# Attention score bias and row maximum: bias tables built on GpSimd, fused add-and-max on VectorE, first heads reordered

A Trainium2 kernel in raw Bass, reviewed for correctness before it was run.

## The reference

~~~python
import math
import jax, jax.numpy as jnp
from jax import lax
import numpy as np
D_MODEL = 1024
BATCH = 1
SEQ = 512
DEPTH = 2
DEC_BATCH = 8
DEC_SEQ = 8
PAST_LEN = 1024
PAGE_SIZE = 128
N_A = DEPTH // 2
N_B = DEPTH - N_A
D_RNN = D_MODEL
LRU_BW = 256
LRU_BLOCKS = D_RNN // LRU_BW
CONV_W = 4
LRU_C = 8.0
HEAD_DIM = 64
N_HEADS = D_MODEL // HEAD_DIM
N_KV = max(1, N_HEADS // 8)
GROUP = N_HEADS // N_KV
WINDOW = 128
D_FF = ((8 * D_MODEL // 3 + 127) // 128) * 128
EPS = 1e-6
NEG = -1e30
kernel_name = 'yoco_hawk_swa_sink_alibi_decoder'
def rms_norm(x, g):
    xf = x.astype(jnp.float32)
    y = xf * lax.rsqrt(jnp.mean(xf * xf, axis=-1, keepdims=True) + EPS)
    return (y * g.astype(jnp.float32)).astype(x.dtype)
def swiglu(x, w_gu, w_down):
    gu = x @ w_gu
    return (jax.nn.silu(gu[..., :D_FF]) * gu[..., D_FF:]) @ w_down
def alibi_slopes():
    return jnp.exp2(-8.0 * jnp.arange(1, N_HEADS + 1, dtype=jnp.float32) / N_HEADS)
def causal_conv(x, prefix, w, b):
    xe = jnp.concatenate([prefix.astype(x.dtype), x], axis=1)
    t = x.shape[1]
    y = b + sum(xe[:, k:k + t] * w[k] for k in range(CONV_W))
    return y, xe[:, xe.shape[1] - (CONV_W - 1):]
def block_diag(x, w, b):
    xb = x.reshape(x.shape[:-1] + (LRU_BLOCKS, LRU_BW))
    y = jnp.einsum('btnc,ncd->btnd', xb, w.astype(jnp.float32))
    return y.reshape(x.shape) + b.astype(jnp.float32)
def rg_lru(x, h0, w_a, b_a, w_x, b_x, lam):
    xf = x.astype(jnp.float32)
    r = jax.nn.sigmoid(block_diag(xf, w_a, b_a))
    i = jax.nn.sigmoid(block_diag(xf, w_x, b_x))
    log_a = -LRU_C * r * jax.nn.softplus(-lam.astype(jnp.float32))
    a = jnp.exp(log_a)
    u = jnp.sqrt(-jnp.expm1(2.0 * log_a)) * (i * xf)
    u = u.at[:, 0].add(a[:, 0] * h0.astype(jnp.float32))
    def combine(left, right):
        al, bl = left
        ar, br = right
        return al * ar, ar * bl + br
    _, h = lax.associative_scan(combine, (a, u), axis=1)
    return h, h[:, -1]
def recurrent_block(x, h0, buf0, w_in, conv_w, conv_b, w_a, b_a, w_x, b_x, lam, w_out):
    proj = x @ w_in
    gate, xr = proj[..., :D_RNN], proj[..., D_RNN:]
    xc, buf = causal_conv(xr, buf0, conv_w, conv_b)
    h, h_last = rg_lru(xc, h0, w_a, b_a, w_x, b_x, lam)
    y = (h.astype(x.dtype) * jax.nn.gelu(gate)) @ w_out
    return y, h_last.astype(x.dtype), buf
def window_attention(q, k, v, q_pos, k_pos, sinks):
    b, n, tq = q.shape[:3]
    qg = q.reshape(b, n, tq, N_KV, GROUP, HEAD_DIM)
    s = jnp.einsum('bnqkgd,bnskd->bnkgqs', qg, k).astype(jnp.float32) * (HEAD_DIM ** -0.5)
    diff = q_pos[:, :, None] - k_pos[:, None, :]
    valid = (diff >= 0) & (diff < WINDOW) & (k_pos[:, None, :] >= 0)
    slopes = alibi_slopes().reshape(N_KV, GROUP)
    bias = -slopes[None, :, :, None, None] * diff.astype(jnp.float32)[:, None, None]
    s = jnp.where(valid[:, None, None], s + bias, NEG)
    sink = sinks.astype(jnp.float32).reshape(N_KV, GROUP)[:, :, None, None]
    m = jnp.maximum(jnp.max(s, axis=-1, keepdims=True), sink)
    p = jnp.exp(s - m)
    p = p / (jnp.sum(p, axis=-1, keepdims=True) + jnp.exp(sink - m))
    o = jnp.einsum('bnkgqs,bnskd->bnqkgd', p.astype(v.dtype), v)
    return o.reshape(b, n, tq, N_HEADS * HEAD_DIM)
def prompt_window_attention(q, k, v, sinks):
    b, t = q.shape[:2]
    nb = t // WINDOW
    qb = q.reshape(b, nb, WINDOW, N_HEADS, HEAD_DIM)
    def band(z):
        zb = z.reshape(b, nb, WINDOW, N_KV, HEAD_DIM)
        prev = jnp.concatenate([jnp.zeros_like(zb[:, :1]), zb[:, :-1]], axis=1)
        return jnp.concatenate([prev, zb], axis=2)
    start = jnp.arange(nb, dtype=jnp.int32)[:, None] * WINDOW
    q_pos = start + jnp.arange(WINDOW, dtype=jnp.int32)[None]
    k_pos = start - WINDOW + jnp.arange(2 * WINDOW, dtype=jnp.int32)[None]
    o = window_attention(qb, band(k), band(v), q_pos, k_pos, sinks)
    return o.reshape(b, t, N_HEADS * HEAD_DIM)
def sample_window_attention(q, k_all, v_all, sinks):
    b, tq = q.shape[:2]
    tk = k_all.shape[1]
    q_pos = PAST_LEN + jnp.arange(tq, dtype=jnp.int32)
    k_pos = PAST_LEN + tq - tk + jnp.arange(tk, dtype=jnp.int32)
    o = window_attention(q.reshape(b, 1, tq, N_HEADS, HEAD_DIM), k_all[:, None], v_all[:, None],
                         q_pos[None], k_pos[None], sinks)
    return o.reshape(b, tq, N_HEADS * HEAD_DIM)
def trunk(x, rg_h0, rg_buf0, cache_k, cache_v, p):
    rg_h, rg_buf = [], []
    k_att = v_att = new_k = new_v = None
    for l in range(DEPTH):
        x = x + 0.5 * swiglu(rms_norm(x, p['ffn1_norm'][l]), p['ffn1_w_gu'][l], p['ffn1_w_down'][l])
        hn = rms_norm(x, p['mix_norm'][l])
        if l < N_A:
            y, hl, bl = recurrent_block(hn, rg_h0[l], rg_buf0[l], p['rg_w_in'][l], p['rg_conv_w'][l],
                                        p['rg_conv_b'][l], p['rg_w_a'][l], p['rg_b_a'][l], p['rg_w_x'][l],
                                        p['rg_b_x'][l], p['rg_lambda'][l], p['rg_w_out'][l])
            rg_h.append(hl)
            rg_buf.append(bl)
        else:
            j = l - N_A
            q = hn @ p['attn_w_q'][j]
            if cache_k is None:
                o = prompt_window_attention(q, k_att, v_att, p['attn_sinks'][j])
            else:
                o = sample_window_attention(q, k_att, v_att, p['attn_sinks'][j])
            y = o @ p['attn_w_o'][j]
        x = x + y
        x = x + 0.5 * swiglu(rms_norm(x, p['ffn2_norm'][l]), p['ffn2_w_gu'][l], p['ffn2_w_down'][l])
        if l == N_A - 1:
            b, t = x.shape[:2]
            kv = rms_norm(x, p['kv_norm']) @ p['w_kv']
            k = kv[..., :N_KV * HEAD_DIM].reshape(b, t, N_KV, HEAD_DIM)
            v = kv[..., N_KV * HEAD_DIM:].reshape(b, t, N_KV, HEAD_DIM)
            if cache_k is None:
                wb = min(WINDOW, t)
                k_att, v_att = k, v
            else:
                wb = cache_k.shape[1]
                k_att = jnp.concatenate([cache_k.astype(k.dtype), k], axis=1)
                v_att = jnp.concatenate([cache_v.astype(v.dtype), v], axis=1)
            new_k = k_att[:, k_att.shape[1] - wb:]
            new_v = v_att[:, v_att.shape[1] - wb:]
    y = rms_norm(x, p['final_norm'])
    return y, jnp.stack(rg_h), jnp.stack(rg_buf), new_k, new_v
def setup_inputs(seed: int = 0) -> dict:
    key = jax.random.key(seed)
    ks = iter(jax.random.split(key, 40))
    f32 = jnp.float32
    def nrm(shape, scale):
        return jax.random.normal(next(ks), shape, f32) * scale
    win_buf = min(WINDOW, PAST_LEN)
    a0 = jax.random.uniform(next(ks), (N_A, D_RNN), f32, 0.9, 0.999)
    s0 = a0 ** (1.0 / LRU_C)
    lam = jnp.log(s0) - jnp.log1p(-s0)
    return {
        'x_prompt': nrm((BATCH, SEQ, D_MODEL), 1.0),
        'x_sample': nrm((DEC_BATCH, DEC_SEQ, D_MODEL), 1.0),
        'state_rg_h': nrm((N_A, DEC_BATCH, D_RNN), 0.5),
        'state_rg_conv': nrm((N_A, DEC_BATCH, CONV_W - 1, D_RNN), 1.0),
        'cache_k': nrm((DEC_BATCH, win_buf, N_KV, HEAD_DIM), 1.0),
        'cache_v': nrm((DEC_BATCH, win_buf, N_KV, HEAD_DIM), 1.0),
        'ffn1_norm': 1.0 + nrm((DEPTH, D_MODEL), 0.01),
        'ffn1_w_gu': nrm((DEPTH, D_MODEL, 2 * D_FF), D_MODEL ** -0.5),
        'ffn1_w_down': nrm((DEPTH, D_FF, D_MODEL), D_FF ** -0.5),
        'mix_norm': 1.0 + nrm((DEPTH, D_MODEL), 0.01),
        'ffn2_norm': 1.0 + nrm((DEPTH, D_MODEL), 0.01),
        'ffn2_w_gu': nrm((DEPTH, D_MODEL, 2 * D_FF), D_MODEL ** -0.5),
        'ffn2_w_down': nrm((DEPTH, D_FF, D_MODEL), D_FF ** -0.5),
        'rg_w_in': nrm((N_A, D_MODEL, 2 * D_RNN), D_MODEL ** -0.5),
        'rg_conv_w': nrm((N_A, CONV_W, D_RNN), CONV_W ** -0.5),
        'rg_conv_b': nrm((N_A, D_RNN), 0.01),
        'rg_w_a': nrm((N_A, LRU_BLOCKS, LRU_BW, LRU_BW), LRU_BW ** -0.5),
        'rg_b_a': nrm((N_A, D_RNN), 0.01),
        'rg_w_x': nrm((N_A, LRU_BLOCKS, LRU_BW, LRU_BW), LRU_BW ** -0.5),
        'rg_b_x': nrm((N_A, D_RNN), 0.01),
        'rg_lambda': lam,
        'rg_w_out': nrm((N_A, D_RNN, D_MODEL), D_RNN ** -0.5),
        'kv_norm': 1.0 + nrm((D_MODEL,), 0.01),
        'w_kv': nrm((D_MODEL, 2 * N_KV * HEAD_DIM), D_MODEL ** -0.5),
        'attn_w_q': nrm((N_B, D_MODEL, N_HEADS * HEAD_DIM), D_MODEL ** -0.5),
        'attn_sinks': nrm((N_B, N_HEADS), 1.0),
        'attn_w_o': nrm((N_B, N_HEADS * HEAD_DIM, D_MODEL), (N_HEADS * HEAD_DIM) ** -0.5),
        'final_norm': 1.0 + nrm((D_MODEL,), 0.01),
    }
def reference(x_prompt, x_sample, state_rg_h, state_rg_conv, cache_k, cache_v,
              ffn1_norm, ffn1_w_gu, ffn1_w_down, mix_norm, ffn2_norm, ffn2_w_gu, ffn2_w_down,
              rg_w_in, rg_conv_w, rg_conv_b, rg_w_a, rg_b_a, rg_w_x, rg_b_x, rg_lambda, rg_w_out,
              kv_norm, w_kv, attn_w_q, attn_sinks, attn_w_o, final_norm):
    p = dict(ffn1_norm=ffn1_norm, ffn1_w_gu=ffn1_w_gu, ffn1_w_down=ffn1_w_down, mix_norm=mix_norm,
             ffn2_norm=ffn2_norm, ffn2_w_gu=ffn2_w_gu, ffn2_w_down=ffn2_w_down,
             rg_w_in=rg_w_in, rg_conv_w=rg_conv_w, rg_conv_b=rg_conv_b, rg_w_a=rg_w_a, rg_b_a=rg_b_a,
             rg_w_x=rg_w_x, rg_b_x=rg_b_x, rg_lambda=rg_lambda, rg_w_out=rg_w_out,
             kv_norm=kv_norm, w_kv=w_kv, attn_w_q=attn_w_q, attn_sinks=attn_sinks, attn_w_o=attn_w_o,
             final_norm=final_norm)
    b = x_prompt.shape[0]
    h0 = jnp.zeros((N_A, b, D_RNN), x_prompt.dtype)
    buf0 = jnp.zeros((N_A, b, CONV_W - 1, D_RNN), x_prompt.dtype)
    y_prompt, p_h, p_conv, p_k, p_v = trunk(x_prompt, h0, buf0, None, None, p)
    y_sample, s_h, s_conv, s_k, s_v = trunk(x_sample, state_rg_h, state_rg_conv, cache_k, cache_v, p)
    return (y_prompt, y_sample, p_h, p_conv, p_k, p_v, s_h, s_conv, s_k, s_v)
_drawn_inputs = setup_inputs
def setup_inputs(seed=0):
    import zlib
    import numpy as np
    out = dict(_drawn_inputs(seed))
    spreads = {}
    factors = {'ffn1_norm': 8.0,
     'mix_norm': 16.37,
     'ffn2_norm': 27.992,
     'rg_b_a': 40.622,
     'rg_b_x': 35.471,
     'kv_norm': 127.086,
     'final_norm': 200.0,
     'rg_conv_b': 4.651,
     'attn_sinks': 64.0}
    for name, (base, spread) in spreads.items():
        noise = np.random.default_rng([zlib.crc32(name.encode()), seed]).standard_normal(out[name].shape)
        drawn = base * np.exp(spread * noise) if base else spread * noise
        out[name] = __import__('jax').numpy.asarray(drawn.astype(out[name].dtype))
    for name, factor in factors.items():
        out[name] = (out[name] * factor).astype(out[name].dtype)
    return out
~~~

## The kernel before

This version passed the check below.

Parts that the change does not touch are left out, as marked.

~~~python
from contextlib import ExitStack
import concourse.bass as bass
from concourse import mybir
F32 = mybir.dt.float32
F32R = mybir.dt.float32r
ALU = mybir.AluOpType
ACT = mybir.ActivationFunctionType
AX_X = mybir.AxisListType.X
P = 128
D_MODEL, SEQ, DEC_BATCH, DEC_SEQ = 1024, 512, 8, 8
NS = DEC_BATCH * DEC_SEQ
NT = SEQ + NS
KD = D_MODEL // P
FT = 22
HF = FT // 2
CONV_W = 4
HEAD_DIM, N_HEADS, N_KV = 64, 16, 2
WINDOW = 128
NBLK = SEQ // WINDOW
NKEY = WINDOW + NS
EPS = 1e-6
PRE = CONV_W - 1
SEG = PRE + DEC_SEQ
NE = PRE + SEQ + DEC_BATCH * SEG
NP = NE - PRE
S0 = SEQ + PRE
NSTATE = 1 + PRE + DEC_BATCH * (1 + PRE)
FIRST = 2 * P
(V_F1A, V_F1B, V_MA, V_MB, V_F2A, V_F2B, V_KV, V_FIN,
 V_CW, V_CB, V_BA, V_BX, V_LAM, N_VEC) = (0, 1, 2, 3, 4, 5, 6, 7, 8, 12, 13, 14, 15, 16)
GU_JOBS, DN_JOBS = 2 * HF, KD
N_FFN = 2 * (GU_JOBS + DN_JOBS)
# ... lines 33 to 67 left out
def build(nc, A):
    base, KT, ACT_JOBS = plan()
    NJ = len(KT)
    act_jobs = set(ACT_JOBS)
    CH = HF * P
    with ExitStack() as ctx:
        def sb(name, shape, dt=F32):
            return ctx.enter_context(nc.sbuf_tensor(name, shape, dt))
        def sem(name):
            return ctx.enter_context(nc.semaphore(name))
# ... lines 78 to 85 left out
        rstd = sb("rstd", [P, NT])
        ssum = sb("ssum", [P, NT])
        sq = sb("sq", [P, 2, NT])
        std = sq[:, 0, :]
# ... lines 90 to 92 left out
        eps = sb("eps_sb", [P, 1])
        sinks = sb("sinks_sb", [P, N_HEADS + 1])
        AR = 12700
        arena = sb("arena", [P, AR])
        ps = ctx.enter_context(nc.psum_tensor("ps", [P, 8, 512], F32))
# ... lines 98 to 105 left out
        up_t = take(2 * NT).rearrange("p (a n) -> p a n", a=2)
        hid = take(2 * NT).rearrange("p (a n) -> p a n", a=2)
        first_sq = arena[:, 0:KD * NT].rearrange("p (m n) -> p m n", m=KD)
        at[0] = 0
        xe = take(2 * NE).rearrange("p (a n) -> p a n", a=2)
        xc = take(4 * NP).rearrange("p (a n) -> p a n", a=4)
        rr = take(2 * NP).rearrange("p (a n) -> p a n", a=2)
        ii = take(2 * NP).rearrange("p (a n) -> p a n", a=2)
        tt = take(2 * NP).rearrange("p (a n) -> p a n", a=2)
        tmp = take(2 * NP).rearrange("p (a n) -> p a n", a=2)
        hh = take(2 * NP).rearrange("p (a n) -> p a n", a=2)
        gate = take(2 * NT).rearrange("p (a n) -> p a n", a=2)
        st_in = take(KD * DEC_BATCH * (1 + PRE)).rearrange("p (m s) -> p m s", m=KD)
        st_out = take(KD * NSTATE).rearrange("p (m s) -> p m s", m=KD)
        lam = take(8 * KD).rearrange("p (a m) -> p a m", a=8)
        decay = lam[:, 6, :]
        ndecay = lam[:, 7, :]
        at[0] = 8 * NT
        kdup = take(N_KV * NT).rearrange("p (g n) -> p g n", g=N_KV)
        v_tok = take((NBLK + 1) * P).rearrange("p (b n) -> p b n", b=NBLK + 1)
        v_t = take(NT)
        vkeep = at[0]
        at[0] = 0
        q_p = take(KD * SEQ).rearrange("p (m n) -> p m n", m=KD)
        q_s = take(8 * NS).rearrange("p (b n) -> p b n", b=DEC_BATCH)
        assert at[0] <= 8 * NT
        at[0] = vkeep - NT
        dist = take(2 * WINDOW)
        bias_c = take(WINDOW)
        bias_n = take(DEC_BATCH * NS).rearrange("p (b n) -> p b n", b=DEC_BATCH)
        kc = take(DEC_BATCH * WINDOW).rearrange("p (b n) -> p b n", b=DEC_BATCH)
        vc = take(DEC_BATCH * P).rearrange("p (b n) -> p b n", b=DEC_BATCH)
        small = take(64)
        prob = [take(4 * 256), take(4 * 256)]
        pt = [take(7 * P), sq.rearrange("p a n -> p (a n)")[:, 0:7 * P]]
        s_s = q_p[:, 0:3, :].rearrange("p m n -> p (m n)").rearrange("p (b n) -> p b n", b=DEC_BATCH)
        ptc = q_p[:, 3:5, :].rearrange("p m n -> p (m n)").rearrange("p (b n) -> p b n", b=DEC_BATCH)
        ptn = q_p[:, 5:7, :].rearrange("p m n -> p (m n)").rearrange("p (b n) -> p b n", b=DEC_BATCH)
        neg_max, row_sum, sink_exp, inv_den = (small[:, 8 * i:8 * i + 8] for i in range(4))
        x_loaded = [sem(f"x_loaded{m}") for m in range(KD)]
        params_loaded = sem("params_loaded")
        consts_loaded = sem("consts_loaded")
        misc_loaded = sem("misc_loaded")
        state_loaded = sem("state_loaded")
        att_loaded = sem("att_loaded")
        raw_landed = [sem(f"raw_landed{i}") for i in range(4)]
        stored = sem("stored")
        side_stored = sem("side_stored")
        first_landed = sem("first_landed")
        first_hi_made = sem("first_hi_made")
        first_lo_made = sem("first_lo_made")
        hi_made = sem("hi_made")
        lo_made = sem("lo_made")
        job_done = sem("job_done")
        dve_evac = sem("dve_evac")
        act_evac = sem("act_evac")
        xs_hi_made = sem("xs_hi_made")
        xs_ready = sem("xs_ready")
        sq_made = sem("sq_made")
        ss_added = sem("ss_added")
        first_sum_012 = sem("first_sum_012")
        first_sq_made = sem("first_sq_made")
        first_added = sem("first_added")
        stat_sum = sem("stat_sum")
        std_made = sem("std_made")
        rstd_made = sem("rstd_made")
        silu_made = sem("silu_made")
# ... lines 173 to 176 left out
        pool_chain = sem("pool_chain")
        lam_exp = sem("lam_exp")
        lam_abs = sem("lam_abs")
        xc_made = sem("xc_made")
        xc_hi_made = sem("xc_hi_made")
        xc_ready = sem("xc_ready")
        conv_saved = sem("conv_saved")
        gate_out = sem("gate_out")
        ix_made = sem("ix_made")
        decay_ready = sem("decay_ready")
        tanh_made = sem("tanh_made")
        a_made = sem("a_made")
        a2_made = sem("a2_made")
        ax_done = sem("ax_done")
        m2_made = sem("m2_made")
        mult_made = sem("mult_made")
        h_made = sem("h_made")
        h_saved = sem("h_saved")
        y_made = sem("y_made")
        y_hi_made = sem("y_hi_made")
        y_ready = sem("y_ready")
        v_tile_used = sem("v_tile_used")
        k_dup_made = sem("k_dup_made")
        v_turned = sem("v_turned")
        sample_scored = sem("sample_scored")
        bias_added = sem("bias_added")
        sample_max = sem("sample_max")
        sample_exp = sem("sample_exp")
        sample_prob = sem("sample_prob")
        sample_turned = sem("sample_turned")
        sample_pt = sem("sample_pt")
        sample_pv = sem("sample_pv")
        v_tok_made = sem("v_tok_made")
        scores_done = sem("scores_done")
        max_made = sem("max_made")
        exp_made = sem("exp_made")
        prob_ready = sem("prob_ready")
        prob_turned = sem("prob_turned")
        pt_ready = sem("pt_ready")
        pv_done = sem("pv_done")
        o_hi_made = sem("o_hi_made")
        att_ready = sem("att_ready")
        y_out = sem("y_out")
        y_out_pool = sem("y_out_pool")
        x_scaled = sem("x_scaled")
        GAIN = [V_F1A, V_MA, V_F2A, V_KV, V_F1B, V_MB, V_F2B]
        FFN_INPUT = [0, 2, 4, 6]
        Y_DVE = 5
        Y_STORES = ((0, 2), (2, Y_DVE), (Y_DVE, KD))
        Y_ORDER = (0, 5, 1, 2, 6, 3, 4, 7)
        dve_done = [0]
        for j in range(NJ):
            dve_done.append(dve_done[-1] + (j not in act_jobs))
        def evac(j):
            return dve_done[j + 1]
        def slot_free(pe, j):
            if j < 2:
                return
            if j - 2 in act_jobs:
                pe.wait_ge(act_evac, 4 * (j - 1 - dve_done[j - 1]))
            else:
                pe.wait_ge(dve_evac, dve_done[j - 1])
        def wv(s, r, k):
            return s[:, r, k * P:(k + 1) * P]
        def act_tile(a, k):
            return a[:, k * NT:(k + 1) * NT]
        def conv_at(m):
# ... lines 244 to 246 left out
        EVEN = ((0, 288), (288, 288))
        BLOCKS = ((0, 256), (256, 320))
        PADDED = ((0, NP // 2), (NP // 2, NP // 2))
# ... lines 250 to 314 left out
        def _(pe):
# ... lines 316 to 344 left out
            def stats(s):
# ... lines 346 to 350 left out
                for c, (o, width) in enumerate(EVEN):
                    ins = nc.tensor.matmul(ps[:, 4 + c, 0:width], ones[:, :], ssum[:, o:o + width],
                                           start=True, stop=True)
                ins.then_inc(stat_sum, 1)
            def turn_values():
                pe.wait_ge(dve_evac, evac(base["kv"] + 1))
                pe.wait_ge(misc_loaded, 32)
                for b in range(NBLK):
                    nc.tensor.transpose(ps[:, 6, b * P:(b + 1) * P], v_t[:, b * P:(b + 1) * P], ident[:, :])
                nc.tensor.transpose(ps[0:NS, 7, 0:P], v_t[:, SEQ:NT], ident[:, :]).then_inc(v_turned, 1)
# ... lines 361 to 449 left out
            def attention():
                def scores(h):
                    m, p, g = h // 2, 64 * (h % 2), h // 8
                    b0 = 4 if h % 2 == 0 else 0
                    if h >= 2:
                        pe.wait_ge(exp_made, h - 1)
# ... lines 456 to 528 left out
            def sample_scores(s):
                for g in range(N_KV):
                    if s == 0:
                        pe.wait_ge(exp_made, N_HEADS - 1 + g)
                    elif g == 0:
                        pe.wait_ge(pt_ready, N_HEADS)
                    else:
                        pe.wait_ge(att_ready, KD)
                    if s == g == 0:
                        pe.wait_ge(att_loaded, 16 * 5)
                    r = slice(64 * g, 64 * g + 64)
                    for b in range(4 * s, 4 * s + 4):
# ... lines 541 to 585 left out
            for c, (o, width) in enumerate(EVEN):
                ins = nc.tensor.matmul(ps[:, 4 + c, 0:width], ones[:, :], sq[:, (KD - 1) % 2, o:o + width],
                                       start=False, stop=True)
            ins.then_inc(stat_sum, 1)
        @block.scalar
        def _(act):
            def prep(c, slot, par, kt, landed, used=None):
# ... lines 593 to 595 left out
                nc.scalar.activation(w_hi[:, par, 0:kt * P], raw[:, slot, 0:kt * P],
                                     ACT.Copy).then_inc(hi_made, 1)
            def prep_next(j):
                c = j + 2
                if c < NJ:
# ... lines 601 to 614 left out
            def root(stat):
                act.wait_ge(stat_sum, stat + 1)
                nc.scalar.activation(two(std), ps[:, 4:6, 0:288], ACT.Sqrt, bias=eps[:, 0:1],
                                     scale=1.0 / D_MODEL).then_inc(std_made, 1)
# ... lines 619 to 754 left out
            def exponentials(h):
                b0 = 4 if h % 2 == 0 else 0
                o = 4 * (h % 2)
                two_banks = ps[:, b0:b0 + 2, :].rearrange("p a n -> p (a n)")
                act.wait_ge(max_made, h + 1)
                nc.scalar.activation(sink_exp[:, o:o + 4], neg_max[:, o:o + 4], ACT.Exp, bias=sinks[:, h:h + 1])
                if h >= 2:
# ... lines 762 to 833 left out
        def _(dve):
            chain = [0]
            def own(ins):
                chain[0] += 1
                ins.then_inc(dve_chain, 1)
                dve.wait_ge(dve_chain, chain[0])
            def prep(c, slot, par, kt):
                dve.wait_ge(hi_made, c + 1)
                nc.vector.tensor_tensor(w_lo[:, par, 0:kt * P], raw[:, slot, 0:kt * P],
                                        w_hi[:, par, 0:kt * P].bitcast(F32), ALU.subtract).then_inc(lo_made, 1)
            def prep_next(j):
                c = j + 2
                if c < NJ:
                    prep(c, c % 4, c % 2, KT[c])
            def split_x(s, m, stat):
# ... lines 849 to 853 left out
                if stat is not None:
# ... lines 855 to 857 left out
                    if m >= 1 and (stat, m) != (6, KD - 1):
                        nc.vector.tensor_tensor(ssum[:, :], ssum[:, :], sq[:, m % 2, :], ALU.add).then_inc(ss_added, 1)
            def invert(stat):
                dve.wait_ge(std_made, stat + 1)
                nc.vector.reciprocal(rstd[:, :], std).then_inc(rstd_made, 1)
                dve.wait_ge(rstd_made, stat + 1)
            def down(j0, s, stat, factor):
                for m in range(KD):
                    dve.wait_ge(job_done, j0 + m + 1)
                    dve.wait_ge(dve_evac, evac(j0 + m - 1))
                    nc.vector.scalar_tensor_tensor(two(x[:, m, :]), ps2((j0 + m) % 2), factor, two(x[:, m, :]),
                                                   ALU.mult, ALU.add).then_inc(dve_evac, 1)
                    prep_next(j0 + m)
                    split_x(s, m, stat)
            def ffn(f, s, stat):
                for half in range(2):
# ... lines 874 to 892 left out
                    def static(v):
                        j = j0 + 2 * v
                        unit(j, u0 + v, evac(j + 1), v % 2, j0 % 2, slice(v * NT, (v + 1) * NT),
                             lambda: prep_next(j) if j else None, lambda: prep_next(j + 1))
                    peeled = int(f == half == 0)
                    for v in range(2 * peeled):
# ... lines 899 to 911 left out
            def lru_constants():
                v = params[:, V_LAM, :]
                nc.vector.scalar_tensor_tensor(lam[:, 0, :], v, -1.0, v, ALU.mult, ALU.max).then_inc(lam_abs, 1)
                dve.wait_ge(lam_exp, 1)
                own(nc.vector.tensor_scalar(lam[:, 2, :], lam[:, 1, :], 2.0, None, ALU.add))
                own(nc.vector.reciprocal(lam[:, 3, :], lam[:, 2, :]))
                own(nc.vector.tensor_tensor(lam[:, 2, :], lam[:, 1, :], lam[:, 3, :], ALU.mult))
                own(nc.vector.tensor_tensor(lam[:, 3, :], lam[:, 2, :], lam[:, 2, :], ALU.mult))
                own(nc.vector.tensor_scalar(lam[:, 4, :], lam[:, 3, :], 1.0 / 17, None, ALU.mult))
                for k in range(7, 0, -1):
                    own(nc.vector.scalar_tensor_tensor(lam[:, 4, :], lam[:, 4, :], 1.0 / (2 * k + 1), lam[:, 3, :],
                                                       ALU.add, ALU.mult))
                own(nc.vector.scalar_tensor_tensor(lam[:, 5, :], lam[:, 4, :], 1.0, lam[:, 2, :], ALU.add, ALU.mult))
                own(nc.vector.tensor_scalar(lam[:, 4, :], v, -1.0, 0.0, ALU.mult, ALU.max))
                own(nc.vector.scalar_tensor_tensor(lam[:, 3, :], lam[:, 5, :], 2.0, lam[:, 4, :], ALU.mult, ALU.add))
                nc.vector.tensor_scalar(decay, lam[:, 3, :], -8.0, None, ALU.mult)
                nc.vector.tensor_scalar(ndecay, lam[:, 3, :], 8.0, None, ALU.mult).then_inc(decay_ready, 1)
            def recurrent():
# ... lines 930 to 945 left out
                def conv(m):
                    r = m % 2
                    dve.wait_ge(dve_evac, evac(base["xr", m]))
                    if m >= 4:
                        dve.wait_ge(ix_made, m - 3)
                    own(nc.vector.tensor_scalar(xc[:, m % 4, :], xe[:, r, 0:NP], params[:, V_CW, m:m + 1],
                                                params[:, V_CB, m:m + 1], ALU.mult, ALU.add))
                    for k in range(1, CONV_W):
                        ins = nc.vector.scalar_tensor_tensor(xc[:, m % 4, :], xe[:, r, k:k + NP],
                                                             params[:, V_CW + k, m:m + 1], xc[:, m % 4, :],
                                                             ALU.mult, ALU.add)
                        if k < CONV_W - 1:
                            own(ins)
                    ins.then_inc(xc_made, 1)
                def rest_conv(m):
# ... lines 961 to 968 left out
                def square_of_multiplier(m):
                    r = m % 2
                    dve.wait_ge(tanh_made, m + 1)
                    dve.wait_ge(a2_made, m + 1)
                    nc.vector.scalar_tensor_tensor(tt[:, r, :], tmp[:, r, :], 1.0, tt[:, r, :], ALU.add,
                                                   ALU.mult).then_inc(m2_made, 1)
                def scan(m):
# ... lines 976 to 978 left out
                    dve.wait_ge(a_made, m + 1)
                    own(nc.vector.tensor_tensor(ii[:, r, :], ii[:, r, :], tt[:, r, :], ALU.mult))
                    before = slice(S0 - 1, S0 - 1 + SEG * (DEC_BATCH - 1) + 1, SEG)
                    nc.vector.memset(rr[:, r, before], 0.0)
                    own(nc.vector.tensor_copy(ii[:, r, before], st_in[:, m, 0:DEC_BATCH]))
                    if m >= 2:
                        dve.wait_ge(h_saved, m - 1)
                    nc.vector.tensor_tensor_scan(hh[:, r, :], rr[:, r, :], ii[:, r, :], 0.0, ALU.mult,
                                                 ALU.add).then_inc(h_made, 1)
                def gated(m):
                    r = m % 2
# ... lines 990 to 1000 left out
                def conv_input(m):
                    evacuate_x(m, base["xr", m])
                    if m % 2:
                        rest_conv(m - 1)
                    prep_next(base["xr", m])
                    conv(m)
                conv_input(0)
                conv_input(1)
                rest_conv(1)
                for n in range(KD // 2):
                    a, b = 2 * n, 2 * n + 1
                    if n + 1 < KD // 2:
                        conv_input(a + 2)
                        conv_input(b + 2)
                    prep_next(base["ax", n])
                    if n:
                        rest_y(a - 2)
# ... lines 1018 to 1022 left out
                    evacuate_gate(a, base["gate", a])
                    prep_next(base["gate", a])
                    scan(a)
                    scan(b)
                    evacuate_gate(b, base["gate", b])
                    prep_next(base["gate", b])
                    gated(a)
                    gated(b)
# ... lines 1031 to 1034 left out
            def key_value():
# ... lines 1036 to 1042 left out
                ins.then_inc(dve_evac, 1)
                prep_next(j)
                for m in range(KD):
                    split_x(4, m, None)
                dve.wait_ge(job_done, j + 2)
                nc.vector.tensor_tensor(two(v_t), ps2((j + 1) % 2), two(rstd[:, :]), ALU.mult).then_inc(dve_evac, 1)
                prep_next(j + 1)
                dve.wait_ge(v_turned, 1)
                nc.vector.tensor_copy(v_tok[:, 0:NBLK, :].rearrange("p b n -> p (b n)"), ps[:, 6, :])
                nc.vector.tensor_copy(v_tok[0:NS, NBLK, :], ps[0:NS, 7, 0:P]).then_inc(v_tok_made, 1)
            def attention():
                j0 = base["q"]
                scale = HEAD_DIM ** -0.5
                by_seq = lambda v: v.rearrange("p (b t) -> p b t", b=DEC_BATCH)
                dve.wait_ge(att_loaded, 16 * 5)
                dve.wait_ge(misc_loaded, 32)
                for m in range(KD):
                    j = j0 + m
                    g = m // 4
                    dve.wait_ge(job_done, j + 1)
                    nc.vector.scalar_tensor_tensor(q_p[:, m, :].rearrange("p (a n) -> p a n", a=2), ps2(j % 2, 256), scale,
                                                   rstd[:, 0:SEQ].rearrange("p (a n) -> p a n", a=2),
                                                   ALU.mult, ALU.mult)
                    for p in range(2):
                        t = (2 * (m % 4) + p) * DEC_SEQ
                        ins = nc.vector.scalar_tensor_tensor(
                            q_s[64 * g:64 * g + 64, :, t:t + DEC_SEQ],
                            by_seq(ps[64 * p:64 * p + 64, 2 * (j % 2) + 1, 256:256 + NS]), scale,
                            by_seq(rstd[64 * g:64 * g + 64, SEQ:NT]), ALU.mult, ALU.mult)
                    ins.then_inc(dve_evac, 1)
                    if m < KD - 1:
                        prep_next(j)
                    if m == 4:
                        maximum(0)
                    if m == 5:
                        normalise(0)
                    if m == 6:
                        maximum(1)
                for h in range(2, N_HEADS + 1):
                    if h < N_HEADS:
                        maximum(h)
                    normalise(h - 1)
                    if h == 2:
                        prep_next(j0 + KD - 1)
                    if h >= 4 and h % 2 == 0:
                        rest_o((h - 4) // 2)
                sample_maximum(0)
                rest_o(KD - 1)
                sample_maximum(1)
                sample_normalise(0)
                sample_normalise(1)
                dve.wait_ge(o_hi_made, KD + 1)
                nc.vector.tensor_tensor(sample_cols(act_lo), sample_o, sample_cols(act_hi).bitcast(F32),
                                        ALU.subtract).then_inc(att_ready, 1)
            def maximum(h):
                slope = 2.0 ** (-8.0 * (h + 1) / N_HEADS)
                o = 4 * (h % 2)
                b0 = 4 if h % 2 == 0 else 0
                s0 = ps[:, b0, P:2 * P]
                s3 = ps[:, b0:b0 + 2, :].rearrange("p a n -> p (a n)")[:, 256:1024].rearrange("p (b n) -> p b n", b=3)
                dve.wait_ge(scores_done, h + 1)
                nc.vector.scalar_tensor_tensor(s0, dist[:, P:2 * P], slope, s0, ALU.mult, ALU.add)
                own(nc.vector.scalar_tensor_tensor(s3, dist.unsqueeze(1).broadcast_to([P, 3, 256]), slope, s3,
                                                   ALU.mult, ALU.add))
                nc.vector.tensor_reduce(neg_max[:, o:o + 1], s0, AX_X, ALU.max)
                own(nc.vector.tensor_reduce(neg_max[:, o + 1:o + 4], s3, AX_X, ALU.max))
                nc.vector.tensor_scalar(neg_max[:, o:o + 4], neg_max[:, o:o + 4], sinks[:, h:h + 1], -1.0,
                                        ALU.max, ALU.mult).then_inc(max_made, 1)
            def normalise(h):
                o = 4 * (h % 2)
                dve.wait_ge(exp_made, h + 1)
                own(nc.vector.tensor_tensor(inv_den[:, o:o + 4], row_sum[:, o:o + 4], sink_exp[:, o:o + 4], ALU.add))
                own(nc.vector.reciprocal(inv_den[:, o:o + 4], inv_den[:, o:o + 4]))
                for b in range(NBLK):
                    t = slice(256 * b + (0 if b else P), 256 * (b + 1))
                    ins = nc.vector.tensor_scalar(prob[h % 2][:, t], prob[h % 2][:, t],
                                                  inv_den[:, o + b:o + b + 1], None, ALU.mult)
                ins.then_inc(prob_ready, 1)
            def sample_maximum(s):
                seqs = slice(4 * s, 4 * s + 4)
                pairs = lambda v: v.rearrange("p (c a) n -> p c a n", a=2)
                for g in range(N_KV):
                    r = slice(64 * g, 64 * g + 64)
                    b0 = (4, 0)[g] + 2 * s
                    dve.wait_ge(sample_scored, 2 * s + g + 1)
                    src = ps[r, b0:b0 + 2, 0:2 * NKEY].rearrange("p c (a n) -> p c a n", a=2)
                    dst = pairs(s_s[r, seqs, :])
                    nc.vector.tensor_tensor(dst[:, :, :, 0:WINDOW], src[:, :, :, 0:WINDOW],
                                            bias_c[r, :].unsqueeze(1).unsqueeze(1).broadcast_to([64, 2, 2, WINDOW]), ALU.add)
                    ins = nc.vector.tensor_tensor(dst[:, :, :, WINDOW:NKEY], src[:, :, :, WINDOW:NKEY],
                                                  pairs(bias_n[r, seqs, :]), ALU.add)
                ins.then_inc(bias_added, 1)
                dve.wait_ge(bias_added, s + 1)
                own(nc.vector.tensor_reduce(neg_max[:, seqs], s_s[:, seqs, :], AX_X, ALU.max))
                nc.vector.tensor_scalar(neg_max[:, seqs], neg_max[:, seqs], sinks[:, N_HEADS:N_HEADS + 1], -1.0,
                                        ALU.max, ALU.mult).then_inc(sample_max, 1)
            def sample_normalise(s):
                seqs = slice(4 * s, 4 * s + 4)
                dve.wait_ge(sample_exp, s + 1)
                own(nc.vector.tensor_tensor(inv_den[:, seqs], row_sum[:, seqs], sink_exp[:, seqs], ALU.add))
                own(nc.vector.reciprocal(inv_den[:, seqs], inv_den[:, seqs]))
                nc.vector.tensor_tensor(s_s[:, seqs, :], s_s[:, seqs, :],
                                        inv_den[:, seqs].unsqueeze(2).broadcast_to([P, 4, NKEY]),
                                        ALU.mult).then_inc(sample_prob, 1)
            def rest_o(m):
# ... lines 1148 to 1161 left out
            for m in range(3, KD):
                dve.wait_ge(first_sq_made, m - 2)
                if m > 3:
                    dve.wait_ge(first_added, m - 3)
                nc.vector.tensor_tensor(ssum[:, :], first_sq[:, 0, :] if m == 3 else ssum[:, :], first_sq[:, m, :],
                                        ALU.add).then_inc(first_added, 1)
                if m == 3:
                    prep(1, 1, 1, KT[1])
            prep_next(0)
            invert(0)
            ffn(0, 1, 1)
# ... lines 1173 to 1185 left out
            for half in range(2):
# ... lines 1187 to 1189 left out
                for m in range(Y_DVE):
                    nc.vector.scalar_tensor_tensor(x[:, m, t], x[:, m, t], params[:, V_FIN, m:m + 1], rstd[:, t],
                                                   ALU.mult, ALU.mult).then_inc(y_out, 1)
        @block.gpsimd
        def _(pool):
            pool.dma_start(ident[:, :], A["ident"]).then_inc(misc_loaded, 16)
            pool.dma_start(sinks[:, :], A["sinks"]).then_inc(misc_loaded, 16)
            pool.dma_start(A["ck_out"], A["cache_k"][:, DEC_SEQ:, :]).then_inc(side_stored, 16)
            pool.dma_start(A["cv_out"], A["cache_v"][:, DEC_SEQ:, :]).then_inc(side_stored, 16)
            pool.dma_start(st_in, A["st_in"]).then_inc(state_loaded, 16)
            for m in range(3):
                pool.wait_ge(x_loaded[m], 16)
                nc.gpsimd.tensor_tensor(first_sq[:, m, :], x[:, m, :], x[:, m, :], ALU.mult).then_inc(pool_chain, 1)
            for m in (1, 2):
                pool.wait_ge(pool_chain, m + 2)
                nc.gpsimd.tensor_tensor(first_sq[:, 0, :], first_sq[:, 0, :], first_sq[:, m, :],
                                        ALU.add).then_inc(pool_chain if m == 1 else first_sum_012, 1)
            def save_conv(m):
                r = m % 2
                pool.wait_ge(dve_evac, evac(base["xr", m]))
                nc.gpsimd.tensor_copy(st_out[:, m, 1:1 + PRE], xe[:, r, SEQ:SEQ + PRE])
                nc.gpsimd.tensor_copy(
                    st_out[:, m, 1 + PRE + DEC_BATCH:].rearrange("p (b k) -> p b k", b=DEC_BATCH),
                    seg(xe[:, r, :], DEC_SEQ, PRE)).then_inc(conv_saved, 1)
            def save_h(m):
                pool.wait_ge(h_made, m + 1)
                last = SEQ + PRE + DEC_SEQ - 1
                nc.gpsimd.tensor_copy(st_out[:, m, 0:1], hh[:, m % 2, SEQ - 1:SEQ])
                nc.gpsimd.tensor_copy(
                    st_out[:, m, 1 + PRE:1 + PRE + DEC_BATCH],
                    hh[:, m % 2, last:last + SEG * (DEC_BATCH - 1) + 1:SEG]).then_inc(h_saved, 1)
            save_conv(0)
            save_conv(1)
            for n in range(KD // 2):
                if n + 1 < KD // 2:
                    save_conv(2 * n + 2)
                    save_conv(2 * n + 3)
                for m in (2 * n, 2 * n + 1):
                    pool.wait_ge(act_evac, 2 * m + 2)
                    pool.wait_ge(xc_made, m + 1)
                    nc.gpsimd.tensor_tensor(ii[:, m % 2, :], ii[:, m % 2, :], xc[:, m % 4, :],
                                            ALU.mult).then_inc(ix_made, 1)
                save_h(2 * n)
                save_h(2 * n + 1)
            pool.wait_ge(h_saved, KD)
            pool.wait_ge(conv_saved, KD)
            pool.dma_start(A["st_out"], st_out).then_inc(side_stored, 16)
            pool.wait_ge(dve_evac, evac(base["kv"]))
            for g in range(N_KV):
                ins = nc.gpsimd.tensor_copy(kdup[64 * (1 - g):64 * (1 - g) + 64, g, :], kdup[64 * g:64 * g + 64, g, :])
            ins.then_inc(k_dup_made, 1)
            pool.wait_ge(dve_evac, evac(base["kv"] + 1))
            keep = slice(SEQ - WINDOW, NT)
            for g in range(N_KV):
                pool.dma_start(A["k_new"][64 * g:64 * g + 64, :], kdup[64 * g:64 * g + 64, g, keep]).then_inc(side_stored, 16)
            pool.dma_start(A["v_new"], v_t[:, keep]).then_inc(side_stored, 16)
            pool.wait_ge(side_stored, 16 * 6)
            pool.wait_ge(v_turned, 1)
            pool.dma_start(dist, A["dist"]).then_inc(att_loaded, 16)
            pool.dma_start(bias_c, A["bias_c"]).then_inc(att_loaded, 16)
            pool.dma_start(bias_n, A["bias_n"]).then_inc(att_loaded, 16)
            pool.dma_start(kc, A["k_cT"]).then_inc(att_loaded, 16)
            pool.dma_start(vc, A["cache_v"].rearrange("b s n -> s b n")).then_inc(att_loaded, 16)
            pool.wait_ge(x_scaled, KD - Y_DVE)
            for half in range(2):
                pool.wait_ge(rstd_made, 7 + half)
                t = slice(288 * half, 288 * (half + 1))
                for m in range(Y_DVE, KD):
                    nc.gpsimd.tensor_tensor(x[:, m, t], x[:, m, t], rstd[:, t], ALU.mult).then_inc(y_out_pool, 1)
def kernel(**inputs):
    import numpy as np
    import concourse.bacc as bacc
    from concourse.bass_utils import run_bass_kernel_spmd
    a = {k: np.asarray(v) for k, v in inputs.items()}
    f32 = np.float32
    def chunks(w):
        k, n = w.shape
        return w.reshape(k // P, P, n // P, P).transpose(2, 1, 0, 3).reshape(n // P, P, k)
    gu, dn = [], []
    for l in range(2):
        for which in ("ffn1", "ffn2"):
            g = chunks(a[f"{which}_w_gu"][l]).reshape(2, FT, P, D_MODEL)
            gu.append(g.transpose(1, 0, 2, 3).reshape(2 * FT, P, D_MODEL))
            w = a[f"{which}_w_down"][l]
            for half in range(2):
                dn.append(chunks(w[half * HF * P:(half + 1) * HF * P]))
    w_in = chunks(a["rg_w_in"][0])
    ax = np.stack([a["rg_w_a"][0], a["rg_w_x"][0]])
    ax = ax.reshape(2, 4, 2, P, 2, P).transpose(1, 3, 4, 0, 2, 5).reshape(4, P, D_MODEL)
    rec = [w_in[KD:KD + 2]]
    for n in range(KD // 2):
        rec += [w_in[KD + 2 * n + 2:KD + 2 * n + 4], ax[n:n + 1], w_in[2 * n:2 * n + 2]]
    q, c = np.arange(P)[:, None], np.arange(2 * WINDOW)[None]
    diff = WINDOW + q - c
    dist = np.where((diff >= 0) & (diff < WINDOW), -diff, -1e33).astype(f32)
    head, t = np.arange(P)[:, None] // DEC_SEQ, np.arange(P)[:, None] % DEC_SEQ
    slope = np.exp2(-8.0 * (head + 1) / N_HEADS)
    s = np.arange(WINDOW)[None]
    bias_c = np.where(s > t, -slope * (WINDOW + t - s), -1e30).astype(f32)
    b, tk = np.arange(NS)[None] // DEC_SEQ, np.arange(NS)[None] % DEC_SEQ
    bias_n = np.stack([np.where((b == i) & (tk <= t), -slope * (t - tk), -1e30) for i in range(DEC_BATCH)],
                      axis=1).astype(f32)
    vecs = [a["ffn1_norm"][0], a["ffn1_norm"][1], a["mix_norm"][0], a["mix_norm"][1], a["ffn2_norm"][0],
            a["ffn2_norm"][1], a["kv_norm"], a["final_norm"], *a["rg_conv_w"][0], a["rg_conv_b"][0],
            a["rg_b_a"][0], a["rg_b_x"][0], a["rg_lambda"][0]]
    sinks = a["attn_sinks"][0]
    states = np.concatenate([a["state_rg_h"][0].T, a["state_rg_conv"][0].reshape(-1, D_MODEL).T], axis=1)
    arrays = {
# ... lines 1298 to 1301 left out
        "eps": np.full((P, 1), EPS, f32),
        "sinks": np.concatenate([np.broadcast_to(sinks, (P, N_HEADS)), np.repeat(sinks, DEC_SEQ)[:, None]], axis=1),
        "st_in": states.reshape(KD, P, -1).transpose(1, 0, 2),
        "w_gu": np.concatenate(gu),
# ... lines 1306 to 1313 left out
        "k_cT": a["cache_k"].reshape(DEC_BATCH, WINDOW, P).transpose(2, 0, 1),
        "dist": dist, "bias_c": bias_c, "bias_n": bias_n,
    }
    outs = {"yT": (KD, P, NT), "st_out": (P, KD, NSTATE), "k_new": (P, WINDOW + NS), "v_new": (P, WINDOW + NS),
            "ck_out": (DEC_BATCH, WINDOW - DEC_SEQ, P), "cv_out": (DEC_BATCH, WINDOW - DEC_SEQ, P)}
    nc = bacc.Bacc("TRN2", target_bir_lowering=False, num_devices=1)
    A = {}
    for name, v in arrays.items():
        arrays[name] = np.ascontiguousarray(v)
        A[name] = nc.dram_tensor(name, v.shape, F32, kind="ExternalInput").ap()
    for name, shape in outs.items():
        A[name] = nc.dram_tensor(name, shape, F32, kind="ExternalOutput").ap()
# ... lines 1326 to 1339 left out
~~~

## The change

The change takes the multiplication of the ALiBi distances by the head slope off VectorE. GpSimd now builds `dist * slope` for each head into a two-slot table laid over `ssum`, which is idle during attention. VectorE then runs one fused instruction per block that adds the table to the scores in PSUM and takes the row maximum, seeded with the head's sink, so a separate reduction pass is no longer needed. `normalise(1)` and the pending weight split are moved ahead of `maximum(2)` so that VectorE has work while those scores are produced.

~~~diff
--- before.py
+++ after.py
@@ -135,8 +135,9 @@
         bias_n = take(DEC_BATCH * NS).rearrange("p (b n) -> p b n", b=DEC_BATCH)
         kc = take(DEC_BATCH * WINDOW).rearrange("p (b n) -> p b n", b=DEC_BATCH)
         vc = take(DEC_BATCH * P).rearrange("p (b n) -> p b n", b=DEC_BATCH)
         small = take(64)
+        alibi = ssum[:, 0:512].rearrange("p (a n) -> p a n", a=2)
         prob = [take(4 * 256), take(4 * 256)]
         pt = [take(7 * P), sq.rearrange("p a n -> p (a n)")[:, 0:7 * P]]
         s_s = q_p[:, 0:3, :].rearrange("p m n -> p (m n)").rearrange("p (b n) -> p b n", b=DEC_BATCH)
         ptc = q_p[:, 3:5, :].rearrange("p m n -> p (m n)").rearrange("p (b n) -> p b n", b=DEC_BATCH)
@@ -206,8 +207,9 @@
         sample_turned = sem("sample_turned")
         sample_pt = sem("sample_pt")
         sample_pv = sem("sample_pv")
         v_tok_made = sem("v_tok_made")
+        alibi_made = sem("alibi_made")
         scores_done = sem("scores_done")
         max_made = sem("max_made")
         exp_made = sem("exp_made")
         prob_ready = sem("prob_ready")
@@ -1077,14 +1079,15 @@
                     if m == 5:
                         normalise(0)
                     if m == 6:
                         maximum(1)
+                normalise(1)
+                prep_next(j0 + KD - 1)
                 for h in range(2, N_HEADS + 1):
                     if h < N_HEADS:
                         maximum(h)
-                    normalise(h - 1)
-                    if h == 2:
-                        prep_next(j0 + KD - 1)
+                    if h > 2:
+                        normalise(h - 1)
                     if h >= 4 and h % 2 == 0:
                         rest_o((h - 4) // 2)
                 sample_maximum(0)
                 rest_o(KD - 1)
@@ -1094,21 +1097,20 @@
                 dve.wait_ge(o_hi_made, KD + 1)
                 nc.vector.tensor_tensor(sample_cols(act_lo), sample_o, sample_cols(act_hi).bitcast(F32),
                                         ALU.subtract).then_inc(att_ready, 1)
             def maximum(h):
-                slope = 2.0 ** (-8.0 * (h + 1) / N_HEADS)
                 o = 4 * (h % 2)
-                b0 = 4 if h % 2 == 0 else 0
-                s0 = ps[:, b0, P:2 * P]
-                s3 = ps[:, b0:b0 + 2, :].rearrange("p a n -> p (a n)")[:, 256:1024].rearrange("p (b n) -> p b n", b=3)
+                two_banks = ps[:, 4 - 4 * (h % 2):6 - 4 * (h % 2), :].rearrange("p a n -> p (a n)")
                 dve.wait_ge(scores_done, h + 1)
-                nc.vector.scalar_tensor_tensor(s0, dist[:, P:2 * P], slope, s0, ALU.mult, ALU.add)
-                own(nc.vector.scalar_tensor_tensor(s3, dist.unsqueeze(1).broadcast_to([P, 3, 256]), slope, s3,
-                                                   ALU.mult, ALU.add))
-                nc.vector.tensor_reduce(neg_max[:, o:o + 1], s0, AX_X, ALU.max)
-                own(nc.vector.tensor_reduce(neg_max[:, o + 1:o + 4], s3, AX_X, ALU.max))
-                nc.vector.tensor_scalar(neg_max[:, o:o + 4], neg_max[:, o:o + 4], sinks[:, h:h + 1], -1.0,
-                                        ALU.max, ALU.mult).then_inc(max_made, 1)
+                dve.wait_ge(alibi_made, h + 1)
+                for b in range(NBLK):
+                    c = 0 if b else P
+                    v = two_banks[:, 256 * b + c:256 * (b + 1)]
+                    ins = nc.vector.tensor_tensor_reduce(v, v, alibi[:, h % 2, c:], 1.0, sinks[:, h:h + 1], ALU.add,
+                                                         ALU.max, neg_max[:, o + b:o + b + 1])
+                own(ins)
+                nc.vector.tensor_scalar(neg_max[:, o:o + 4], neg_max[:, o:o + 4], -1.0, None,
+                                        ALU.mult).then_inc(max_made, 1)
             def normalise(h):
                 o = 4 * (h % 2)
                 dve.wait_ge(exp_made, h + 1)
                 own(nc.vector.tensor_tensor(inv_den[:, o:o + 4], row_sum[:, o:o + 4], sink_exp[:, o:o + 4], ALU.add))
@@ -1249,8 +1251,15 @@
             pool.dma_start(bias_c, A["bias_c"]).then_inc(att_loaded, 16)
             pool.dma_start(bias_n, A["bias_n"]).then_inc(att_loaded, 16)
             pool.dma_start(kc, A["k_cT"]).then_inc(att_loaded, 16)
             pool.dma_start(vc, A["cache_v"].rearrange("b s n -> s b n")).then_inc(att_loaded, 16)
+            pool.wait_ge(att_loaded, 16 * 5)
+            pool.wait_ge(stat_sum, 5)
+            for h in range(N_HEADS):
+                if h >= 2:
+                    pool.wait_ge(max_made, h - 1)
+                nc.gpsimd.tensor_scalar(alibi[:, h % 2, :], dist, 2.0 ** (-8.0 * (h + 1) / N_HEADS), None,
+                                        ALU.mult).then_inc(alibi_made, 1)
             pool.wait_ge(x_scaled, KD - Y_DVE)
             for half in range(2):
                 pool.wait_ge(rstd_made, 7 + half)
                 t = slice(288 * half, 288 * (half + 1))
~~~

## The check

The check is the build for the chip, then a run in the instruction-level simulator with its race detector on. The run must end, and the outputs must be finite and agree with the reference within bounds. The ways it can end:

A. it passes
B. a data race: two accesses to the same memory (SBUF, PSUM or DRAM) that nothing orders, a PSUM bank conflict among them
C. a semaphore race: a wait that different increments can meet, or an increment or clear that is not ordered with a wait and can change what the wait sees
D. deadlock or hang: instructions wait on each other for ever, whether the build finds the cycle, the simulator stops, or the run times out
E. NaN or inf turns up in an output or on the way
F. wrong values: finite, but they differ from the reference by more than the check allows
G. a read of memory that was never written or still holds another tile's data, or an access out of bounds
H. the build refuses the kernel: no space, an operand or instruction that the hardware rules do not allow, or a check of the builder such as low-precision accumulation
I. the chip stops the program with an error

## The review, before the run

**Reuse of `ssum` as `alibi`.** The table takes 2 × 256 = 512 of `ssum`'s 576 columns.
- Earlier side: the visible `split_x`, `invert` and `rstd_made` numbers fit stats 0 to 5 before the final one, with stat 4 feeding the query projection. `ins.then_inc(stat_sum, 1)` fires once per stat, so `pool.wait_ge(stat_sum, 5)` means that the PE has read the stat 4 sum. All earlier writes of `ssum` come before that read.
- Later side: the next sum is stat 5, over the output projection. It needs `x` evacuated by VectorE after `maximum(15)` in program order. No visible attention code uses `ssum`; the transposed probabilities borrow `sq`.

**Table slots.** GpSimd writes slot `h % 2` after `pool.wait_ge(max_made, h - 1)`, so maxima 0 to h-2 are finished. VectorE reads after `dve.wait_ge(alibi_made, h + 1)`. There are sixteen increments and the largest wait is 16. For h = 2 the wait is `max_made` 1, met by `maximum(0)` at m == 4. No cycle arises here. `dist` is covered by `pool.wait_ge(att_loaded, 16 * 5)`, which matches five DMAs of 16.

**GpSimd queue.** The new loop sits after the attention loads and before `x_scaled`. Earlier waits are unchanged, and nothing between them needs an attention result. GpSimd touches only SBUF.

**Shapes.** Block 0 uses columns 128:256 with `alibi[:, h % 2, 128:]`. Blocks 1 to 3 use 256 columns each. These are the old `s0` and `s3` ranges, and no block crosses a 512-column bank. `4 - 4 * (h % 2)` gives banks 4–5 for even heads and 0–1 for odd heads, as before. Only one input is in PSUM, which the Trainium skill's PSUM page requires of VectorE.

**`neg_max`.** It is now written by the fused instruction. `exponentials(h-2)` reads the same four columns, but `scores_done` h+1 follows the PE's `pe.wait_ge(exp_made, h - 1)`. `own(ins)` on the fourth instruction covers the first three, the pattern the old reductions used. The negation then reads settled values and raises `max_made`. `sinks` is covered by `misc_loaded` 32.

**Numerics.** The smallest slope is 2^-8, so masked entries become about -4e30 for the last head; every slope is below 1, so they stay finite. Multiply then add gives the same two fp32 operations as before. Seeding the maximum with the sink equals the old `max(max s, sink)`, provided the fifth argument is the reduction's initial value.

**Loop reorder.** `normalise(1)` runs once before the loop and `if h > 2` skips it inside, so heads 0 to 15 are each normalised once. It needs `exp_made` 2, which depends on `maximum(1)` at m == 6, already issued.

The moved `prep_next(j0 + KD - 1)` waits for `hi_made`, which ScalarE raises. It used to follow `maximum(2)` and now precedes it. If ScalarE ran `exponentials(2)` before that split, VectorE would wait for ScalarE and ScalarE for `max_made` 3, a deadlock. If ScalarE makes the split right after `exponentials(1)`, there is no cycle. The ScalarE attention order is in the omitted lines. Earlier splits run one per query job, and this one needs only the last query job and its load, so an early place is likely but unproved.

**Least trust.** This hoisted `prep_next` comes first. Next is `tensor_tensor_reduce` with a per-partition seed and a PSUM output, because no other visible call shows its signature.

**Chances.**
A 64%
B 4%
C 1%
D 14%
E 1%
F 5%
G 1%
H 9%
I 1%

Forecast: A.

## The result

The version failed with a data race.

~~~text
RaceCondition: Serialization hazard (Pool instruction with Q7 core 0 reading SBUF partitions 64-79 then Pool instruction with Q7 core 4 reading SBUF partitions 64-79): the earlier instruction is Pool instruction #58 and engine Pool is only synchronized with Pool instructions through #55 when the current instruction issues; two Q7 cores both reading, or both writing, the same 16 SBUF partitions at the same time can corrupt data and hang the Pool engine (seen on trn2 hardware). Make the Pool engine wait for the earlier instruction's completion before it issues the current one.
Earlier instruction:
I-11695 :  PL TensorCopy out=[dt.float32@arena_set+5184:[[12700, 64], [1, 576]]] in=[dt.float32@arena_set+817984:[[12700, 64], [1, 576]]]  update:S[k_dup_made]++1
Current instruction:
I-11709 :  PL TensorScalarPtr wait:S[stat_sum]>=5 out=[dt.float32@ssum_set:[[576, 128], [1, 256]]] in=[dt.float32@arena_set+6400:[[12700, 128], [1, 256]], 0.7071067811865476] op0=AluOpType.mult reverse0=False op1=AluOpType.bypass reverse1=False apply_transpose=False is_tensor_scalar_addr=False is_scalar_tensor_tensor=False is_tensor_tensor_scan=False negate_second_output=False  update:S[alibi_made]++1
~~~

## The repair

A later version passed the same check. Against the failing version:

~~~diff
--- before.py
+++ after.py
@@ -1248,18 +1248,19 @@
             pool.wait_ge(side_stored, 16 * 6)
             pool.wait_ge(v_turned, 1)
             pool.dma_start(dist, A["dist"]).then_inc(att_loaded, 16)
             pool.dma_start(bias_c, A["bias_c"]).then_inc(att_loaded, 16)
             pool.dma_start(bias_n, A["bias_n"]).then_inc(att_loaded, 16)
             pool.dma_start(kc, A["k_cT"]).then_inc(att_loaded, 16)
             pool.dma_start(vc, A["cache_v"].rearrange("b s n -> s b n")).then_inc(att_loaded, 16)
             pool.wait_ge(att_loaded, 16 * 5)
             pool.wait_ge(stat_sum, 5)
+            pool.wait_ge(k_dup_made, 1)
             for h in range(N_HEADS):
                 if h >= 2:
                     pool.wait_ge(max_made, h - 1)
                 nc.gpsimd.tensor_scalar(alibi[:, h % 2, :], dist, 2.0 ** (-8.0 * (h + 1) / N_HEADS), None,
                                         ALU.mult).then_inc(alibi_made, 1)
             pool.wait_ge(x_scaled, KD - Y_DVE)
             for half in range(2):
                 pool.wait_ge(rstd_made, 7 + half)
                 t = slice(288 * half, 288 * (half + 1))
~~~

## Why

**The fault.** The new loop on GpSimd issues its first table without waiting for GpSimd's own earlier cross-half copy. The two lines are far apart in the same queue:

`ins = nc.gpsimd.tensor_copy(kdup[64 * (1 - g):64 * (1 - g) + 64, g, :], kdup[64 * g:64 * g + 64, g, :])`

`nc.gpsimd.tensor_scalar(alibi[:, h % 2, :], dist, 2.0 ** (-8.0 * (h + 1) / N_HEADS), None, ALU.mult)`

**Which instructions these are.** The arena row is 12700 elements. The earlier input starts at 817984 = 64 × 12700 + 5184, so it begins on partition 64 at column 5184. `kdup` starts at 8 × 576 = 4608, and its second slot at 5184. The copy is therefore g = 1, reading partitions 64–127 and writing 0–63. It also carries the update of `k_dup_made`.

The current instruction reads column 6400. `vkeep` is 4608 + 1152 + 640 + 576 = 6976, and `dist` starts at `vkeep - NT` = 6400. Its immediate 0.7071 is 2^-0.5, so it is the table for h = 0.

**Why the check objects.** The bytes are different: one reads `kdup`, the other `dist`. The hazard is between Q7 cores. In the copy, core 0 reads partitions 64–79. In the full-height table instruction, core 4 reads those same partitions. If the copy has not finished when the table issues, two cores can read the same 16 partitions at once.

**Why nothing orders them.** The waits on GpSimd between the two are these:
- `dve_evac` for the value job, `side_stored` and `v_turned`;
- `att_loaded`, raised by the five loads;
- `stat_sum`, which the tool prints on the current instruction.

None of them follows the copy's completion. The key stores read `kdup[64 * g:64 * g + 64, g, keep]`, the source halves, so they do not depend on the duplicates either. The tool accordingly finds Pool synchronised only through #55, with the copy at #58.

In the version before, the next GpSimd compute instruction after the copies was the final `x` scaling. It stood behind `x_scaled` and `rstd_made`, and that version passed. The change placed a 128-partition instruction much closer to the copies.

**The repair.** The single added line is `pool.wait_ge(k_dup_made, 1)`, before the loop. The increment is on the last of the two copies, which is the instruction named as the earlier one. The table now issues only after it completes, which is what the message asks for. This is a real order on the engine, so it cures the fault and does not merely silence the check. The wait closes no cycle, because the increment comes from an earlier instruction of the same queue whose own waits are unchanged.

Nothing else differs. The reuse of `ssum`, the fused add-and-maximum, the hoisted `normalise(1)` and `prep_next`, and the `max_made` waits all stand in the version that passed.

**Not settled.** The message names only the g = 1 copy. Whether the g = 0 copy, with its halves reversed, would have been reported as well is not shown. The simulator stops at an ordering that is not guaranteed; how often the two would overlap in time is not shown. The wait could equally stand right after the copies (not run).

## On a chip

Possibly: the tool message says that two Q7 cores reading the same 16 partitions at once can corrupt data and hang the Pool engine, and that this was seen on trn2 hardware. The Trainium skill's "GPSIMD Engine Reference" supports the premise that consecutive Pool instructions are no barrier between cores, though its own warning concerns reads of freshly written partitions. Five DMA loads are issued and awaited between the copy and the table, so whether they would overlap in this kernel is not run.

## The review in hindsight

The step that fell short is "Earlier waits are unchanged, and nothing between them needs an attention result. GpSimd touches only SBUF." Both sentences are true, but the queue was checked for a blocked wait only. It was taken for granted that GpSimd's own instructions need no ordering among themselves when they share no bytes.

The GpSimd code shows the pattern before any run, though the rule that reads alone can clash comes from the tool message: the skill page named above warns of reads of freshly written partitions. The g = 1 `kdup` copy reads partitions 64–127, so a core reads partitions outside its usual sixteen. `k_dup_made` is raised there and never awaited on GpSimd. The new loop is the next compute instruction, and it covers all 128 partitions. A data race got 4%.

The largest suspicion, a deadlock at the hoisted `prep_next`, and the next, the form of `tensor_tensor_reduce`, were both empty: the repaired version keeps these lines and passes. The findings on `ssum`, the two table slots, `neg_max` and the loop reorder stand for the same reason.

## What to carry to other kernels

When a change adds a GpSimd instruction, list the earlier GpSimd instructions that may still be running, not only those that touch the same bytes. A GpSimd copy whose input starts on partition 64, as in the g = 1 copy here, makes a core read partitions that another core serves in an ordinary instruction. Before a later GpSimd instruction in which another core reads those partitions, put a wait that covers that copy's completion, or an explicit drain. Waits on DMAs or on other engines count only if they follow from that completion.
